# A change to a kernel

A Trainium2 kernel in Tile for eight cores. Each change is traced through the code before it is run; then its result is given, and at the end why.

## The inputs

From the reference program:

~~~python
D_MODEL = 1024
BATCH = 1
SEQ = 2048
DEPTH = 2
MEM_LEN = 256
MIX_W = D_MODEL
GROUP_W = MIX_W // 4
N_FOX_HEADS = 4
N_SB_HEADS = 4
N_MLA_HEADS = 4
N_MEM_HEADS = 4
HEAD_DIM = GROUP_W // 4
MLA_Q_RANK = 256
MLA_KV_RANK = 128
MLA_NOPE = HEAD_DIM
MLA_ROPE = 32
MLA_V = GROUP_W // N_MLA_HEADS
ROPE_THETA = 10000.0
BLOCK_Q = 128
LN_EPS = 1e-5
RMS_EPS = 1e-6
FOX_FORGET_BIAS_INIT = 3.0
DEEPNORM_ALPHA = (2 * DEPTH) ** 0.25
DEEPNORM_BETA = (8 * DEPTH) ** -0.25
SPLIT_SIZES = (GROUP_W, GROUP_W, GROUP_W, N_FOX_HEADS,
               GROUP_W, GROUP_W, GROUP_W,
               MLA_Q_RANK, MLA_KV_RANK, MLA_ROPE,
               GROUP_W,
               MIX_W)
IN_COLS = sum(SPLIT_SIZES)
kernel_name = 'hybrid_fox_stickbreak_mla_memory_deepnorm'
_drawn_inputs = setup_float32
def setup_float32(seed: int = 0) -> dict:
    key = jax.random.key(0)
    ks = jax.random.split(key, 18)
    f32 = jnp.float32
    nrm = lambda k, shape: jax.random.normal(k, shape, f32)
    return {
        'x': nrm(ks[0], (BATCH, SEQ, D_MODEL)),
        'mem': nrm(ks[1], (BATCH, MEM_LEN, D_MODEL)),
        'ln_in_g': 1.0 + 0.02 * nrm(ks[2], (D_MODEL,)),
        'ln_in_b': 0.02 * nrm(ks[3], (D_MODEL,)),
        'mem_ln_g': 1.0 + 0.02 * nrm(ks[4], (D_MODEL,)),
        'mem_ln_b': 0.02 * nrm(ks[5], (D_MODEL,)),
        'w_in': nrm(ks[6], (DEPTH, D_MODEL, IN_COLS)) * D_MODEL ** -0.5,
        'b_forget': FOX_FORGET_BIAS_INIT + 0.1 * nrm(ks[7], (DEPTH, N_FOX_HEADS)),
        'mla_q_norm_g': 1.0 + 0.02 * nrm(ks[8], (DEPTH, MLA_Q_RANK)),
        'w_mla_q_up': nrm(ks[9], (DEPTH, MLA_Q_RANK, N_MLA_HEADS * (MLA_NOPE + MLA_ROPE))) * MLA_Q_RANK ** -0.5,
        'mla_kv_norm_g': 1.0 + 0.02 * nrm(ks[10], (DEPTH, MLA_KV_RANK)),
        'w_mla_kv_up': nrm(ks[11], (DEPTH, MLA_KV_RANK, N_MLA_HEADS * (MLA_NOPE + MLA_V))) * MLA_KV_RANK ** -0.5,
        'w_mem_kv': nrm(ks[12], (DEPTH, D_MODEL, 2 * GROUP_W)) * D_MODEL ** -0.5,
        'w_out': nrm(ks[13], (DEPTH, MIX_W, D_MODEL)) * (MIX_W ** -0.5 * DEEPNORM_BETA),
        'ln_g': 1.0 + 0.02 * nrm(ks[14], (DEPTH, D_MODEL)),
        'ln_b': 0.02 * nrm(ks[15], (DEPTH, D_MODEL)),
    }
def setup_float32(seed=0):
    import zlib
    import numpy as np
    out = dict(_drawn_inputs(seed))
    spreads = {}
    factors = {'mem': 3.798,
     'ln_in_g': 2.77,
     'ln_in_b': 2.906,
     'mem_ln_g': 8.0,
     'mem_ln_b': 8.0,
     'b_forget': 64.0,
     'mla_q_norm_g': 8.0,
     'w_mla_q_up': 3.846,
     'mla_kv_norm_g': 8.0,
     'w_mla_kv_up': 3.198,
     'w_mem_kv': 3.494}
    for name, (base, spread) in spreads.items():
        noise = np.random.default_rng([zlib.crc32(name.encode()), seed]).standard_normal(out[name].shape)
        drawn = base * np.exp(spread * noise) if base else spread * noise
        out[name] = __import__('jax').numpy.asarray(drawn.astype(out[name].dtype))
    for name, factor in factors.items():
        out[name] = (out[name] * factor).astype(out[name].dtype)
    return out
def setup_inputs():
    return {k: jnp.asarray(v).astype(jnp.bfloat16) for k, v in setup_float32(0).items()}
~~~

## The kernel

This version passes the check below. Parts that the changes do not touch are left out, as marked.

~~~python
import numpy as np
from concourse import bass, mybir
F32 = mybir.dt.float32
F16 = mybir.dt.float16
BF = mybir.dt.bfloat16
AF = mybir.ActivationFunctionType
ALU = mybir.AluOpType
AX = mybir.AxisListType
GROUPS = [list(range(8))]
NEG = -1.0e30
ALPHA = 4 ** 0.25
MLA_SCALE = 96 ** -0.5
# ... lines 13 to 15 left out
def _tables():
    p = np.arange(128)
    R, m = p // 16, p % 16
    key = 8 * m + R
    tneg = np.where(key[:, None] >= key[None, :], -1.0, 0.0).astype(np.float16)
# ... lines 21 to 27 stand in the diff
        for s in range(2):
            for i in range(2):
                k = 8 * (m + 16 * i) + R
# ... lines 31 to 36 stand in the diff
    for c in range(8):
        pos = (8 * np.arange(256) + c).astype(np.float32)
        ang = (pos[None, :] * inv[:, None]).astype(np.float32)
        co, si = np.cos(ang), np.sin(ang)
        cs[c, 0] = np.tile(np.concatenate([co, co], 0), (4, 1))
        cs[c, 1] = np.tile(np.concatenate([-si, si], 0), (4, 1))
# ... lines 43 to 49 stand in the diff
    tneg_np, tri_np, m2_np, mt_np, cs_np = _tables()
    import ml_dtypes
    d_tneg = nc.inline_tensor(tneg_np, name="c_tneg")
    d_tri = nc.inline_tensor(tri_np, name="c_tri")
    d_m2 = nc.inline_tensor(m2_np, name="c_mtwo")
    d_mt = nc.inline_tensor(mt_np, name="c_mt")
    d_cs = nc.inline_tensor(cs_np, name="c_cs")
    eye = np.eye(128, dtype=np.float32)
    d_i32 = nc.inline_tensor(eye, name="c_eyef")
    d_i16 = nc.inline_tensor(eye.astype(np.float16), name="c_eyeh")
    d_ibf = nc.inline_tensor(eye.astype(ml_dtypes.bfloat16), name="c_eyeb")
    pid = nc.partition_id()
# ... lines 62 to 68 stand in the diff
        psp = es.enter_context(tc.psum_pool(name="psp", bufs=4))
        def ps_tile(dt=F32, n=512):
            return psp.tile([128, n], dt, tag="ps", name="ps")
        def big_tile():
            return big.tile([128, 1024], F32, tag="big", name="bigt")
        i32 = cp.tile([128, 128], F32, name="i32")
        i16 = cp.tile([128, 128], F16, name="i16")
        ibf = cp.tile([128, 128], BF, name="ibf")
        tneg = cp.tile([128, 128], F16, name="tneg")
        nones = cp.tile([128, 128], F16, name="nones")
# ... lines 79 to 95 stand in the diff
            src = ins[name_dram] if l is None else ins[name_dram][l]
            nc.scalar.dma_start(out=t[:, 0:n], in_=src.rearrange("(k p) -> p k", p=128), )
            f = cp.tile([128, 8], F32, name="lf_" + name_dram + str(l))
            nc.vector.tensor_copy(out=f[:, 0:n], in_=t[:, 0:n])
            return f
# ... lines 101 to 127 stand in the diff
        VM = pp.tile([128, 16, 260], F16, name="VM")
# ... lines 129 to 146 stand in the diff
                return PT[:, 0:2048].rearrange("p (t w) -> p t w", t=8)[:, 2 * j:2 * j + 2, 32 * j:256]
            return PT[:, 2048:3072].rearrange("p (t w) -> p t w", t=8)[:, 2 * j - 8:2 * j - 6, 32 * j - 128:128]
        def pt_blk(PT, t, b):
            if t < 8:
                return PT[:, t * 256 + b * 128:t * 256 + b * 128 + 128]
            return PT[:, 2048 + (t - 8) * 128:2048 + (t - 7) * 128]
        def next_pt():
# ... lines 154 to 192 stand in the diff
                ps = ps_tile()
                for b in range(2):
                    nc.tensor.transpose(out=ps[:, b * 128:(b + 1) * 128], in_=n[:, b, kt * 128:(kt + 1) * 128], identity=i32[:])
                nc.scalar.activation(out=hi[:, kt, :], in_=ps[:, 0:256], func=AF.Identity, bias=bb[:, kt:kt + 1], scale=g[:, kt:kt + 1])
                if lo is not None:
                    tmp = tp.tile([128, 256], F32, name="thl", bufs=1)
                    nc.vector.tensor_scalar(out=tmp[:], in0=ps[:, 0:256], scalar1=g[:, kt:kt + 1], scalar2=bb[:, kt:kt + 1], op0=ALU.mult, op1=ALU.add)
                    nc.vector.tensor_tensor(out=lo[:, kt, :], in0=tmp[:], in1=hi[:, kt, :], op=ALU.subtract)
        def projT(ps_ap, wv, c0, hs):
            n = 8 * len(hs)
            i = 0
            for hT in hs:
                for kt in range(8):
                    nc.tensor.matmul(ps_ap, lhsT=wv[:, kt, c0:c0 + 128], rhs=hT[:, kt, :], start=(i == 0), stop=(i == n - 1))
                    i += 1
        def projR(ps_ap, wv, n, hs, b):
            k = 8 * len(hs)
            i = 0
            for hT in hs:
                for kt in range(8):
                    nc.tensor.matmul(ps_ap, lhsT=hT[:, kt, b * 128:(b + 1) * 128], rhs=wv[:, kt, 0:n], start=(i == 0), stop=(i == k - 1))
                    i += 1
        def v4(ap, e=65):
            return ap.rearrange("p (h e) -> p h e", e=e)
# ... lines 217 to 220 left out
        def split_heads(ps, hi, lo, hp, scale, perm=False):
            for e in range(2):
                h = 2 * hp + e
                if perm:
                    nc.scalar.mul(out=aperm(hi[0:64, h, :]), in_=tperm(ps[64 * e:64 * e + 64, 0:256]), mul=scale)
                else:
                    nc.scalar.mul(out=hi[0:64, h, :], in_=ps[64 * e:64 * e + 64, 0:256], mul=scale)
            if lo is not None:
                hu = tp.tile([128, 256], F16, name="hu", bufs=1)
                nc.scalar.mul(out=hu[:], in_=ps[:, 0:256], mul=scale)
                lu = tp.tile([128, 256], F16, name="lu", bufs=1)
                nc.vector.scalar_tensor_tensor(out=lu[:], in0=ps[:, 0:256], scalar=scale, in1=hu[:], op0=ALU.mult, op1=ALU.subtract)
                for e in range(2):
                    nc.vector.tensor_copy(out=lo[0:64, 2 * hp + e, :], in_=lu[64 * e:64 * e + 64, :])
        def max_causal(h, Q, K, rows, mx):
            m1 = tp.tile([128, 1], F32, name="m1")
            for (qb, kb) in ((0, 0), (1, 0), (1, 1)):
                bt = big_tile()
                for c in range(2):
                    nc.tensor.matmul(bt[:, c * 512:(c + 1) * 512].rearrange("p (r t) -> p r t", t=8), lhsT=Q[0:rows, h, qb * 128:(qb + 1) * 128],
                                     rhs=K[0:rows, h, 1024 * c:1024 * c + 1024].rearrange("p (r t) -> p r t", t=16)[:, :, 8 * kb:8 * kb + 8], start=True, stop=True)
                if qb == 1 and kb == 0:
                    nc.vector.tensor_reduce(out=m1[:], in_=bt[:], axis=AX.X, op=ALU.max)
# ... lines 244 to 256 stand in the diff
                ps = ps_tile()
                pv = ps[:, 0:2 * W].rearrange("p (i w) -> p i w", i=2)
                nc.tensor.matmul(pv[:, :, 0:32], lhsT=ibf[:], rhs=mt[:, msk, :].rearrange("p (i w) -> p i w", i=2), start=True, stop=False, skip_group_check=True)
# ... lines 260 to 273 left out
        def pv_causal(h, PT, V):
            ps = ps_tile()
            for b in range(2):
                nt = 8 * (b + 1)
                for t in range(nt):
                    nc.tensor.matmul(ps[:, b * 128:b * 128 + 65], lhsT=pt_blk(PT, t, b), rhs=V[:, t, h * 65:(h + 1) * 65],
                                     start=(t == 0), stop=(t == nt - 1))
            return ps
        def gate_out(ps, col, mix, sg, norm=True):
            if norm:
                rz = tp.tile([128, 2], F32, name="rz")
# ... lines 285 to 291 stand in the diff
            offs.append(o)
            o += 256 - 32 * (t // 2)
        TOT = o
# ... lines 295 to 325 stand in the diff
            wKF = wslot(l, LCOLS["fk"], 256)
            wckv = wp.tile([128, 2080], BF, tag="w", name="w")
# ... lines 328 to 338 left out
            for s in range(2):
                for k in range(2):
                    dst = wqr[:, s, k, :].rearrange("p (h e) -> p h e", h=4)
                    src = wqu[:, k, 0:384].rearrange("p (h e) -> p h e", h=4)
                    if s == 0:
                        nc.gpsimd.tensor_copy(out=dst, in_=src[:, :, 64:96])
                    else:
                        nc.gpsimd.tensor_copy(out=dst[:, :, 0:16], in_=src[:, :, 80:96])
# ... lines 347 to 359 stand in the diff
                def bcast_v(sem, Vall, Vmine, acq, f=260):
                    for b in range(2):
                        bcast(sem, Vall[:, 8 * b:8 * b + 8, :], Vmine[:, b, :], "R (t m) f -> S (R m) t f", acq, sizes=dict(m=16))
# ... lines 363 to 372 left out
                for hp in range(2):
                    ps = ps_tile()
                    projT(ps[:, 0:256], wKF, hp * 128, hi_only)
                    split_heads(ps, KFm, None, hp, 1.0, perm=True)
                bcast(0, KF[0:64], KFm[0:64], "R p h f -> S p h R f", KF[0:64])
# ... lines 378 to 384 stand in the diff
                rr = tp.tile([128, 256], F32, name="rr", bufs=1)
                nc.vector.tensor_scalar(out=rr[:], in0=ps2[:, 0:256], scalar1=1.0 / 128, scalar2=1e-6, op0=ALU.mult, op1=ALU.add)
# ... lines 387 to 392 left out
                if split:
                    nc.vector.tensor_tensor(out=ckh[:, 1, :], in0=cn[:], in1=ckh[:, 0, :], op=ALU.subtract)
                ns = 2 if split else 1
                KMm = tp.tile([128, 2, 4, 256], F16, name="KMm", bufs=1)
# ... lines 397 to 403 stand in the diff
                for h in range(4):
                    nc.gpsimd.tensor_copy(out=aperm(KMm[64:96, 0, h, :]), in_=tperm(r1[64:96, :]))
                if split:
# ... lines 407 to 416 left out
                for b in range(2):
                    ps = ps_tile()
# ... lines 419 to 427 stand in the diff
                    ps = ps_tile()
                    projT(ps[:, 0:256], wKS, hp * 128, hi_only)
                    nc.scalar.copy(out=aperm(KSm[:, hp, :]), in_=tperm(ps[:, 0:256]))
                for b in range(2):
                    ps = ps_tile()
                    projR(ps[:, 0:256], wVS, 256, hi_only, b)
# ... lines 434 to 446 stand in the diff
                projT(ps[:, 0:256], wMQ, hp * 128, hs)
                split_heads(ps, QE, QEL if split else None, hp, 0.125)
            wQF = wslot(l, LCOLS["fq"], 256)
            for hp in range(2):
                ps = ps_tile()
                projT(ps[:, 0:256], wQF, hp * 128, hi_only)
# ... lines 453 to 459 stand in the diff
            ps2 = ps_tile()
            for k in range(2):
                nc.tensor.matmul(ps2[:, 0:256], lhsT=ones32[:], rhs=cs2[:, k, :], start=(k == 0), stop=(k == 1))
# ... lines 463 to 467 left out
            for k in range(2):
                cn = tp.tile([128, 256], F32, name="cn", bufs=1)
                nc.vector.scalar_tensor_tensor(out=cn[:], in0=psc[:, k * 512:k * 512 + 256], scalar=gq[l][:, k:k + 1], in1=rr[:], op0=ALU.mult, op1=ALU.mult)
# ... lines 471 to 477 stand in the diff
                    for k in range(2):
                        nc.tensor.matmul(ps_ap, lhsT=wap(k), rhs=cqh[:, s, k, :], start=(i == 0), stop=(i == 2 * ns - 1))
# ... lines 480 to 486 left out
            psu = ps_tile()
            qup(psu[:, 0:256], lambda k: wqr[:, 0, k, :])
# ... lines 489 to 495 stand in the diff
            hu = tp.tile([128, 256], F16, name="hu", bufs=1)
            nc.scalar.copy(out=hu[:], in_=r1[:])
# ... lines 498 to 505 left out
            for hp in range(2):
                ps = ps_tile()
# ... lines 508 to 545 stand in the diff
                for b in range(2):
                    for kt in range(2):
# ... lines 548 to 560 left out
            Fh = tp.tile([128, 2, 64], F16, name="Fh")
            nc.vector.tensor_scalar(out=Fh[:, 0, :], in0=Ft[:], scalar1=1.0 / 64, scalar2=None, op0=ALU.mult)
# ... lines 563 to 580 stand in the diff
                    tm.append((lambda t: KMf[0:96, h, t::16], QML[0:96, h, :]))
# ... lines 582 to 598 stand in the diff
                    if t == 14:
# ... lines 600 to 616 stand in the diff
                v = t[:, 0:2048].rearrange("p (k n) -> p k n", k=2)
                nc.sync.dma_start(out=v, in_=ins["w_out"][l, i * 256:(i + 1) * 256, :].rearrange("(k p) c -> p k c", p=128))
# ... lines 619 to 625 left out
            for b in range(2):
                bt = big_tile()
# ... lines 628 to 633 left out
            if l == 0:
                transpose_hl(n0, hT, None, g1, b1)
# ... lines 636 to 654 stand in the diff
~~~

## The check

Each version is built for the chip and then run in the instruction-level simulator with its race detector on. The run must end, and the outputs must be finite and agree with the reference within bounds. A version can fail by a data race, a semaphore race, a deadlock, NaN or inf, wrong values, a read of memory that it has not written, or a refusal by the build. The simulator fills memory that was never written with NaN and refuses most reads of bytes that still belong to an earlier tile. Tile gives a tile its slot at its first write; tiles of one tag take their slots in the order in which the code first writes them, while other ready work may be reordered; a deadlock over slots is found when the kernel is built. The race detector takes semaphore waits and drains, with what follows from them, as order. Queue order serves between TensorE's matmuls and transposes, except in the row-tile case below; on another engine it does not order a compute instruction's write after an earlier compute instruction's read, whatever the distance. It also counts as data races, when nothing orders them, two engines on one PSUM bank and 32-partition quadrant, reads included; two matmuls from different row tiles of one tiling mode into one bank and quadrant; and two Pool instructions in which different Q7 cores both read or both write the same 16 partitions, the cores being counted from each operand's start partition. A wait on an engine's compute instruction covers its earlier compute instructions. Most reads of SBUF or PSUM bytes last written under another tensor's name are refused, padding included.

## Change 1, to the kernel above

~~~diff
--- before.py
+++ after.py
@@ -21,7 +21,7 @@
     tri = np.where(key[:, None] <= key[None, :], 1.0, 0.0).astype(np.float32)
     mq = np.arange(128)
     m2 = np.zeros((8, 128, 8, 128), np.float32)
-    mt = np.zeros((8, 2, 128, 2, 32), np.float32)
+    mt = np.zeros((8, 3, 128, 2, 32), np.float32)
     for c in range(8):
         vis = (8 * np.arange(128)[None, None, :] + np.arange(8)[None, :, None]) <= (8 * mq[:, None, None] + c)
         m2[c] = np.where(vis, 0.0, NEG)
@@ -31,6 +31,8 @@
                 q = 8 * np.arange(32) + c
                 v = (k[:, None] <= q[None, :]) if s == 0 else (k[:, None] < q[None, :])
                 mt[c, s, :, i, :] = np.where(v, 0.0, NEG)
+                if s == 1:
+                    mt[c, 2, :, i, :] = v
     half = 16
     inv = (np.float32(10000.0) ** (-np.arange(half, dtype=np.float32) / np.float32(half))).astype(np.float32)
     cs = np.zeros((8, 2, 128, 256), np.float32)
@@ -43,7 +45,7 @@
     import ml_dtypes
     bf = ml_dtypes.bfloat16
     m2 = m2.reshape(8, 128, 8, 8, 16).transpose(0, 1, 2, 4, 3)
-    return tneg, tri, m2.reshape(8, 128, 1024).astype(bf), mt.reshape(8, 2, 128, 64).astype(bf), cs
+    return tneg, tri, m2.reshape(8, 128, 1024).astype(bf), mt.reshape(8, 3, 128, 64).astype(bf), cs
 def kernel(tc, ins, outs):
     nc = tc.nc
     out = outs[0]
@@ -62,7 +64,7 @@
     from contextlib import ExitStack
     with ExitStack() as es:
         cp = es.enter_context(tc.sbuf_pool(name="consts", bufs=1))
-        wp = es.enter_context(tc.sbuf_pool(name="weights", bufs=5))
+        wp = es.enter_context(tc.sbuf_pool(name="weights", bufs=6))
         pp = es.enter_context(tc.sbuf_pool(name="persist", bufs=1))
         tp = es.enter_context(tc.sbuf_pool(name="temps", bufs=2))
         big = es.enter_context(tc.psum_pool(name="big", bufs=2))
@@ -79,17 +81,17 @@
         tri = cp.tile([128, 128], F32, name="tri")
         ones32 = cp.tile([128, 128], F32, name="ones32")
         m2 = cp.tile([128, 1024], BF, name="m2")
-        mt = cp.tile([128, 2, 64], BF, name="mt")
+        mt = cp.tile([128, 3, 64], BF, name="mt")
         cosr = cp.tile([128, 256], F32, name="cosr")
         sinr = cp.tile([128, 256], F32, name="sinr")
         powe = cp.tile([128, 2], F32, name="powe")
         ones16c = cp.tile([128, 16], F32, name="ones16c")
+        d_row = nc.inline_tensor(np.full((1, 8192), 64.0, np.float16), name="c_row")
         xt = tp.tile([128, 2, 1024], BF, tag="fourA", name="xt", bufs=1)
-        memx = tp.tile([128, 2, 1024], BF, tag="fourB", name="memx", bufs=1)
+        memx = tp.tile([32, 1024], BF, tag="QL", name="memx", bufs=1)
         xv = ins["x"].rearrange("b (m c) d -> b c m d", c=8)
         for b in range(2):
             nc.sync.dma_start(out=xt[:, b, :], in_=xv[0, bass.ds(pid, 1), b * 128:(b + 1) * 128, :].rearrange("o p d -> (o p) d"))
-        nc.scalar.dma_start(out=memx[:], in_=ins["mem"][0].rearrange("(b p) d -> p b d", p=128))
         nc.scalar.dma_start(out=i32[:], in_=d_i32[:, :])
         def load_cols(name_dram, l, n=8):
             t = cp.tile([128, 8], BF, name="lc_" + name_dram + str(l))
@@ -101,27 +103,33 @@
         with nc.allow_non_contiguous_dma(reason="small vectors"):
             gin = load_cols("ln_in_g", None)
             bin_ = load_cols("ln_in_b", None)
-            gmem = load_cols("mem_ln_g", None)
-            bmem = load_cols("mem_ln_b", None)
-            g1 = load_cols("ln_g", 0)
-            b1 = load_cols("ln_b", 0)
-            gq = [load_cols("mla_q_norm_g", l, 2) for l in range(2)]
-            gkv = [load_cols("mla_kv_norm_g", l, 1) for l in range(2)]
-        for dst, src in ((i16, d_i16), (ibf, d_ibf), (tneg, d_tneg), (tri, d_tri)):
-            nc.scalar.dma_start(out=dst[:], in_=src[:, :])
-        nc.sync.dma_start(out=m2[:], in_=d_m2[bass.ds(pid, 1), :, :].rearrange("o p d -> (o p) d"))
-        nc.sync.dma_start(out=mt[:], in_=d_mt[bass.ds(pid, 1), :, :, :].rearrange("o s p d -> (o p) s d"))
-        nc.sync.dma_start(out=cosr[:], in_=d_cs[bass.ds(pid, 1), 0, :, :].rearrange("o p d -> (o p) d"))
-        nc.sync.dma_start(out=sinr[:], in_=d_cs[bass.ds(pid, 1), 1, :, :].rearrange("o p d -> (o p) d"))
+        nc.vector.memset(powe[:], -0.5)
+        nc.vector.memset(ones32[:], 1.0)
         nc.vector.memset(nones[:], -1.0)
-        nc.vector.memset(ones32[:], 1.0)
-        nc.vector.memset(powe[:], -0.5)
         nc.vector.memset(ones16c[:], 1.0)
+        memv = ins["mem"][0].rearrange("(k r i) d -> r k i d", k=2, r=8)
+        for k in range(2):
+            nc.sync.dma_start(out=memx[16 * k:16 * k + 16, :], in_=memv[bass.ds(pid, 1), k, :, :].rearrange("o i d -> (o i) d"))
         bfor = cp.tile([128, 2, 4], BF, name="bfor")
         for l in range(2):
             nc.scalar.dma_start(out=bfor[:, l, :], in_=ins["b_forget"][l:l + 1, :].to_broadcast([128, 4]))
+        def late_consts():
+            nonlocal gmem, bmem, g1, b1, gq, gkv
+            with nc.allow_non_contiguous_dma(reason="small vectors"):
+                gkv = [load_cols("mla_kv_norm_g", l, 1) for l in range(2)]
+                gmem = load_cols("mem_ln_g", None)
+                bmem = load_cols("mem_ln_b", None)
+                gq = [load_cols("mla_q_norm_g", l, 2) for l in range(2)]
+                g1 = load_cols("ln_g", 0)
+                b1 = load_cols("ln_b", 0)
+            nc.scalar.dma_start(out=cosr[:], in_=d_cs[bass.ds(pid, 1), 0, :, :].rearrange("o p d -> (o p) d"))
+            nc.scalar.dma_start(out=sinr[:], in_=d_cs[bass.ds(pid, 1), 1, :, :].rearrange("o p d -> (o p) d"))
+            for dst, src in ((i16, d_i16), (ibf, d_ibf), (tneg, d_tneg), (tri, d_tri)):
+                nc.scalar.dma_start(out=dst[:], in_=src[:, :])
+            nc.scalar.dma_start(out=m2[:], in_=d_m2[bass.ds(pid, 1), :, :].rearrange("o p d -> (o p) d"))
+            nc.scalar.dma_start(out=mt[:], in_=d_mt[bass.ds(pid, 1), :, :, :].rearrange("o s p d -> (o p) s d"))
+        gmem = bmem = g1 = b1 = gq = gkv = None
         KF = pp.tile([128, 4, 8, 256], F16, name="KF")
-        KM = pp.tile([128, 4, 8, 256], F16, name="KM")
         KS = pp.tile([128, 2, 8, 256], F16, name="KS")
         VF = pp.tile([128, 16, 260], F16, name="VF")
         VS = pp.tile([128, 16, 260], F16, name="VS")
@@ -129,18 +137,17 @@
         QF = pp.tile([128, 4, 256], F16, name="QF")
         QM = pp.tile([128, 4, 256], F16, name="QM")
         QE = pp.tile([128, 4, 256], F16, name="QE")
-        QEL = pp.tile([128, 4, 256], F16, name="QEL")
         QS = pp.tile([128, 4, 256], F16, name="QS")
-        KEs = [pp.tile([128, 4, 256], F16, name="KE%d" % i) for i in range(2)]
-        KEL = pp.tile([128, 4, 256], F16, name="KEL")
+        KEs = [pp.tile([128, 4, 8, 32], F16, name="KE%d" % i) for i in range(2)]
+        KEL = pp.tile([128, 4, 8, 32], F16, name="KEL")
         VEs = [pp.tile([128, 2, 260], F16, name="VE%d" % i) for i in range(2)]
         Vm = [pp.tile([128, 2, 260], F16, name="Vm" + s) for s in "fsm"]
         spg = pp.tile([128, 16, 4], F32, name="spg")
+        VEm = [pp.tile([32, 260], F16, name="VEm%d" % i) for i in range(2)]
         NPT = 2
         PTs = [pp.tile([128, 3072], F16, name="PT%d" % i) for i in range(NPT)]
         pt_i = [0]
         KFf = KF[:].rearrange("p h r m -> p h (r m)")
-        KMf = KM[:].rearrange("p h r m -> p h (r m)")
         KSf = KS[:].rearrange("p h r m -> p h (r m)")
         def pt_pair(PT, j):
             if j < 4:
@@ -154,39 +161,36 @@
             t = PTs[pt_i[0] % NPT]
             pt_i[0] += 1
             return t
-        for i in range(NPT):
-            nc.gpsimd.memset(PTs[i][:], 0.0)
-        for v in Vm + VEs:
-            nc.gpsimd.memset(v[:].rearrange("p b (h e) -> p b h e", e=65)[:, :, :, 64:65], 2.0)
-        nc.gpsimd.memset(QF[64:96, :, :], 0.0)
-        nc.gpsimd.memset(QF[64:66, :, :], 64.0)
-        nc.gpsimd.memset(QE[64:96, :, :], 0.0)
-        nc.gpsimd.memset(QEL[64:96, :, :], 0.0)
+        def late_memsets():
+            nc.gpsimd.memset(QS[:], 0.0)
+            for i in range(NPT):
+                nc.gpsimd.memset(PTs[i][:], 0.0)
+        for l in range(2):
+            nc.vector.memset(VEm[l][:].rearrange("p (h e) -> p h e", e=65)[:, :, 64:65], 2.0)
+        for v in Vm:
+            nc.vector.memset(v[:].rearrange("p b (h e) -> p b h e", e=65)[:, :, :, 64:65], 2.0)
+        nc.scalar.dma_start(out=KF[64:65].rearrange("o h r m -> o (h r m)"), in_=d_row[:, :])
         for KE in KEs:
-            nc.gpsimd.memset(KE[64:96, :, :], 0.0)
-            nc.gpsimd.memset(KE[96:97, :, :], 64.0)
-        nc.gpsimd.memset(KEL[64:96, :, :], 0.0)
-        nc.gpsimd.memset(KF[64:96, :, :, :], 0.0)
-        nc.gpsimd.memset(KF[96:97, :, :, :], 64.0)
-        nc.gpsimd.memset(KM[96:97, :, :, :], 64.0)
-        nc.gpsimd.memset(QS[:], 0.0)
+            nc.scalar.dma_start(out=KE[64:65].rearrange("o h r m -> o (h r m)"), in_=d_row[:, 0:1024])
+        for i in range(2):
+            nc.scalar.dma_start(out=QF[65 + i:66 + i].rearrange("o h m -> o (h m)"), in_=d_row[:, 0:1024])
         def wslot(l, c0, n, eng=None):
             t = wp.tile([128, 2080], BF, tag="w", name="w")
             v = t[:, 0:8 * n].rearrange("p (k n) -> p k n", k=8)
             (eng or nc.sync).dma_start(out=v, in_=ins["w_in"][l, :, c0:c0 + n].rearrange("(k p) c -> p k c", p=128))
             return v
-        def ln_norm(src, dst):
+        def ln_norm(src, dst, P=128, nb=2):
             mv = tp.tile([128, 2, 2], F32, name="mv")
-            for b in range(2):
+            for b in range(nb):
                 st = tp.tile([128, 2, 6], F32, name="st")
                 for i in range(2):
-                    nc.vector.bn_stats(out=st[:, i, :], in_=src[:, b, i * 512:(i + 1) * 512])
-                nc.vector.bn_aggr(out=mv[:, b, :], in_=st[:])
+                    nc.vector.bn_stats(out=st[0:P, i, :], in_=src[:, b, i * 512:(i + 1) * 512])
+                nc.vector.bn_aggr(out=mv[0:P, b, :], in_=st[0:P])
             rs = tp.tile([128, 2], F32, name="rs")
-            nc.gpsimd.tensor_scalar(out=rs[:], in0=mv[:, :, 1], scalar1=1e-5, scalar2=None, op0=ALU.add)
-            nc.gpsimd.tensor_tensor(out=rs[:], in0=rs[:], in1=powe[:], op=ALU.pow)
-            for b in range(2):
-                nc.vector.tensor_scalar(out=dst[:, b, :], in0=src[:, b, :], scalar1=mv[:, b, 0:1], scalar2=rs[:, b:b + 1],
+            nc.gpsimd.tensor_scalar(out=rs[0:P, 0:nb], in0=mv[0:P, 0:nb, 1], scalar1=1e-5, scalar2=None, op0=ALU.add)
+            nc.gpsimd.tensor_tensor(out=rs[0:P, 0:nb], in0=rs[0:P, 0:nb], in1=powe[0:P, 0:nb], op=ALU.pow)
+            for b in range(nb):
+                nc.vector.tensor_scalar(out=dst[:, b, :], in0=src[:, b, :], scalar1=mv[0:P, b, 0:1], scalar2=rs[0:P, b:b + 1],
                                         op0=ALU.subtract, op1=ALU.mult)
         def transpose_hl(n, hi, lo, g, bb):
             for kt in range(8):
@@ -244,13 +248,13 @@
                 else:
                     nc.vector.tensor_tensor_reduce(out=bt[:], in0=bt[:], in1=m2[:], scale=1.0, scalar=(-3.0e38 if qb == 0 else m1[:]),
                                                    op0=ALU.add, op1=ALU.max, accum_out=mx[:, qb:qb + 1])
-        def put_row(mx2, Q, h):
+        def put_row(mx2, Q, h, rp):
             ms = tp.tile([128, 2], F16, name="ms")
             nc.vector.tensor_scalar(out=ms[:], in0=mx2, scalar1=-1.0 / 64.0, scalar2=None, op0=ALU.mult)
             ps = ps_tile()
             for b in range(2):
                 nc.tensor.matmul(ps[:, b * 128:(b + 1) * 128], lhsT=ms[:, b:b + 1].to_broadcast([128, 128]), rhs=i16[:], start=True, stop=True)
-            nc.vector.tensor_copy(out=Q[96:97, h, :], in_=ps[96:97, 0:256])
+            nc.vector.tensor_copy(out=Q[rp:rp + 1, h, :], in_=ps[rp:rp + 1, 0:256])
         def st_pairs(h, terms, msk, PT, func=AF.Exp, extra=None, outf=None):
             for j in range(8):
                 W = 256 - 32 * j
@@ -285,7 +289,7 @@
                 nc.vector.reciprocal(out=rz[:], in_=ps[:, 0:256].rearrange("p (b e) -> p b e", b=2)[:, :, 64])
             for b in range(2):
                 nc.vector.scalar_tensor_tensor(out=mix[:, b, col:col + 64], in0=ps[:, b * 128:b * 128 + 64], scalar=(rz[:, b:b + 1] if norm else 0.5),
-                                               in1=sg[:, b, col:col + 64], op0=ALU.mult, op1=ALU.mult)
+                                               in1=sg[:, b, col % 256:col % 256 + 64], op0=ALU.mult, op1=ALU.mult)
         offs = []
         o = 0
         for t in range(16):
@@ -295,31 +299,51 @@
         n0 = pp.tile([128, 2, 1024], F32, name="n0")
         hT = pp.tile([128, 8, 256], F16, name="hT")
         hTl = tp.tile([128, 8, 256], F16, tag="hl", name="hTl", bufs=1)
-        memP = tp.tile([128, 2, 8, 256], F16, tag="sg", name="memP", bufs=1)
-        memT, memTl = memP[:, 0], memP[:, 1]
-        mn = tp.tile([128, 2, 1024], F32, tag="big18", name="mn", bufs=1)
         ln_norm(xt, n0)
         transpose_hl(n0, hT, hTl, gin, bin_)
-        ln_norm(memx, mn)
-        transpose_hl(mn, memT, memTl, gmem, bmem)
+        late_consts()
+        def mem_kv(bcast, KEm, KEmL):
+            mn = tp.tile([32, 1, 1024], F32, tag="mix", name="mn", bufs=1)
+            ln_norm(memx[:].rearrange("p (o d) -> p o d", o=1), mn, P=32, nb=1)
+            mT = tp.tile([128, 2, 8, 32], F16, name="mT", bufs=1)
+            ps = ps_tile()
+            for kt in range(8):
+                nc.tensor.transpose(out=ps[:, kt * 32:(kt + 1) * 32], in_=mn[:, 0, kt * 128:(kt + 1) * 128], identity=i32[0:32, 0:32])
+            tmp = tp.tile([128, 256], F32, name="thl", bufs=1)
+            for kt in range(8):
+                nc.vector.tensor_scalar(out=tmp[:, kt * 32:(kt + 1) * 32], in0=ps[:, kt * 32:(kt + 1) * 32], scalar1=gmem[:, kt:kt + 1], scalar2=bmem[:, kt:kt + 1], op0=ALU.mult, op1=ALU.add)
+            nc.scalar.copy(out=mT[:, 0].rearrange("p k m -> p (k m)"), in_=tmp[:])
+            nc.vector.tensor_tensor(out=mT[:, 1].rearrange("p k m -> p (k m)"), in0=tmp[:], in1=mT[:, 0].rearrange("p k m -> p (k m)"), op=ALU.subtract)
+            for l in range(2):
+                wmk = wp.tile([128, 2080], BF, tag="w", name="w")[:, 0:2048].rearrange("p (k n) -> p k n", k=8)
+                wmv = wp.tile([128, 2080], BF, tag="w", name="w")[:, 0:2048].rearrange("p (k n) -> p k n", k=8)
+                nc.sync.dma_start(out=wmk, in_=ins["w_mem_kv"][l, :, 0:256].rearrange("(k p) c -> p k c", p=128))
+                nc.sync.dma_start(out=wmv, in_=ins["w_mem_kv"][l, :, 256:512].rearrange("(k p) c -> p k c", p=128))
+                nn = 2 if l == 0 else 1
+                for cg in range(2):
+                    ps = ps_tile()
+                    for i in range(nn):
+                        for kt in range(8):
+                            nc.tensor.matmul(ps[:, 0:32], lhsT=wmk[:, kt, cg * 128:(cg + 1) * 128], rhs=mT[:, i, kt, :], start=(i == 0 and kt == 0), stop=(i == nn - 1 and kt == 7))
+                    for e in range(2):
+                        src = ps[64 * e:64 * e + 64, 0:32].rearrange("p (k a) -> p a k", k=2)
+                        hi = KEm[0:64, l, 2 * cg + e, :].rearrange("p (a k) -> p a k", k=2)
+                        nc.scalar.copy(out=hi, in_=src)
+                        if l == 0:
+                            nc.vector.tensor_tensor(out=KEmL[0:64, 2 * cg + e, :].rearrange("p (a k) -> p a k", k=2), in0=src, in1=hi, op=ALU.subtract)
+                ps = ps_tile()
+                for kt in range(8):
+                    nc.tensor.matmul(ps[0:32, 0:256], lhsT=mT[:, 0, kt, :], rhs=wmv[:, kt, :], start=(kt == 0), stop=(kt == 7))
+                nc.vector.tensor_copy(out=v4(VEm[l][:])[:, :, 0:64], in_=ps[0:32, 0:256].rearrange("p (h e) -> p h e", e=64))
+            for l in range(2):
+                bcast(4, KEs[l][0:64], KEm[0:64, l], "R p h f -> S p h R f", KEs[l][0:64])
+                bcast(4, VEs[l][:], VEm[l][:], "R (k m) f -> S (R m) k f", VEs[l][:], sizes=dict(m=16))
+            bcast(4, KEL[0:64], KEmL[0:64], "R p h f -> S p h R f", KEL[0:64])
+        KEm = pp.tile([128, 2, 4, 32], F16, name="KEm")
+        KEmL = pp.tile([128, 4, 32], F16, name="KEmL")
         for l in range(2):
             split = l == 0
-            wmk = wp.tile([128, 2080], BF, tag="w", name="w")[:, 0:2048].rearrange("p (k n) -> p k n", k=8)
-            wmv = wp.tile([128, 2080], BF, tag="w", name="w")[:, 0:2048].rearrange("p (k n) -> p k n", k=8)
-            nc.sync.dma_start(out=wmk, in_=ins["w_mem_kv"][l, :, 0:256].rearrange("(k p) c -> p k c", p=128))
-            nc.sync.dma_start(out=wmv, in_=ins["w_mem_kv"][l, :, 256:512].rearrange("(k p) c -> p k c", p=128))
-            mems = [memT, memTl] if split else [memT]
-            for hp in range(2):
-                ps = ps_tile()
-                projT(ps[:, 0:256], wmk, hp * 128, mems)
-                split_heads(ps, KEs[l], KEL if split else None, hp, 1.0)
-            for b in range(2):
-                ps = ps_tile()
-                projR(ps[:, 0:256], wmv, 256, [memT], b)
-                nc.vector.tensor_copy(out=v4(VEs[l][:, b, :])[:, :, 0:64], in_=ps[:, 0:256].rearrange("p (h e) -> p h e", e=64))
-        for l in range(2):
-            split = l == 0
-            KE, VE = KEs[l], VEs[l]
+            KE, VE = KEs[l][:].rearrange("p h r m -> p h (r m)"), VEs[l]
             hs = [hT, hTl] if split else [hT]
             hi_only = [hT]
             wVF = wslot(l, LCOLS["fv"], 260)
@@ -347,13 +371,17 @@
                         nc.gpsimd.tensor_copy(out=dst[:, :, 16:32], in_=src[:, :, 64:80])
             wVS = wslot(l, LCOLS["sv"], 256)
             wKS = wslot(l, LCOLS["sk"], 256)
-            KML = None
-            if split:
-                KML = tp.tile([128, 4, 8, 256], F16, tag="big18", name="KML", bufs=1)
-                KMLf = KML[:].rearrange("p h r m -> p h (r m)")
-            shared = [KF[0:64], KM[0:96], KS[:], VF[:], VS[:], VM[:], spg[:]] + ([KML[0:96]] if split else [])
+            U = tp.tile([128, 18432], F16, tag="U", name="U", bufs=1)
+            KM = U[:, 0:8192].rearrange("p (h r m) -> p h r m", h=4, r=8)
+            KML = U[:, 8192:16384].rearrange("p (h r m) -> p h r m", h=4, r=8)
+            KMf = U[:, 0:8192].rearrange("p (h f) -> p h f", h=4)
+            KMLf = U[:, 8192:16384].rearrange("p (h f) -> p h f", h=4)
+            nc.scalar.dma_start(out=KM[96:97].rearrange("o h r m -> o (h r m)"), in_=d_row[:, :])
+            shared = [KF[0:64], KS[:], VF[:], VS[:], VM[:], spg[:], U[0:96, 0:16384 if split else 8192]]
+            if l == 0:
+                shared += [KEs[0][0:64], KEs[1][0:64], VEs[0][:], VEs[1][:], KEL[0:64]]
             waits = []
-            with tc.collective(replica_groups=GROUPS, shared_outs=shared, sems=4) as cc:
+            with tc.collective(replica_groups=GROUPS, shared_outs=shared, sems=5) as cc:
                 def bcast(sem, dst, src, pat, acq, **kw):
                     inc = cc.remote_dma_broadcast_einops(dst, src, remote_sem=cc.sems[sem], repeat=pat, **kw)
                     waits.append((sem, inc, acq))
@@ -378,7 +406,7 @@
                 bcast_v(0, VF, Vm[0], VF[:])
                 ps = ps_tile()
                 projT(ps[:, 0:256], wckv, 0, hs)
-                cs = tp.tile([128, 256], F32, name="csq", bufs=1)
+                cs = tp.tile([128, 256], F32, tag="csq", name="csq", bufs=1)
                 nc.scalar.square(out=cs[:], in_=ps[:, 0:256])
                 ps2 = ps_tile()
                 nc.tensor.matmul(ps2[:, 0:256], lhsT=ones32[:], rhs=cs[:], start=True, stop=True)
@@ -397,7 +425,7 @@
                 psr = ps_tile()
                 projT(psr[:, 0:256], wckv, 128, hs)
                 r1 = tp.tile([128, 256], F32, name="r1", bufs=1)
-                r2 = tp.tile([128, 256], F32, name="r2", bufs=1)
+                r2 = tp.tile([128, 256], F32, tag="csq", name="r2", bufs=1)
                 nc.vector.tensor_tensor(out=r1[64:96, :], in0=psr[64:96, 0:256], in1=cosr[64:96, :], op=ALU.mult)
                 nc.vector.tensor_tensor(out=r2[64:96, :], in0=psr[96:128, 0:256], in1=sinr[96:128, :], op=ALU.mult)
                 nc.vector.tensor_tensor(out=r1[64:96, :], in0=r1[64:96, :], in1=r2[64:96, :], op=ALU.add)
@@ -419,9 +447,9 @@
                     for i in range(ns):
                         nc.tensor.matmul(ps[:, 0:256].rearrange("p (h e) -> p h e", h=4), lhsT=ckh[:, i, b * 128:(b + 1) * 128], rhs=wv_ap, start=(i == 0), stop=(i == ns - 1))
                     nc.vector.tensor_copy(out=v4(Vm[2][:, b, :])[:, :, 0:64], in_=ps[:, 0:256].rearrange("p (h e) -> p h e", e=64))
-                bcast(1, KM[0:96], KMm[0:96, 0], "R p h f -> S p h R f", KM[0:96])
+                bcast(1, KM[0:96], KMm[0:96, 0], "R p h f -> S p h R f", U[0:96, 0:8192])
                 if split:
-                    bcast(1, KML[0:96], KMm[0:96, 1], "R p h f -> S p h R f", KML[0:96])
+                    bcast(1, KML[0:96], KMm[0:96, 1], "R p h f -> S p h R f", U[0:96, 8192:16384])
                 bcast_v(2, VM, Vm[2], VM[:])
                 KSm = tp.tile([128, 2, 256], F16, name="KSm", bufs=1)
                 for hp in range(2):
@@ -434,13 +462,20 @@
                     nc.vector.tensor_copy(out=v4(Vm[1][:, b, :])[:, :, 0:64], in_=ps[:, 0:256].rearrange("p (h e) -> p h e", e=64))
                 bcast(3, KS[:], KSm[:], "R p h f -> S p h R f", KS[:])
                 bcast_v(3, VS, Vm[1], VS[:])
-                for s in range(4):
+                if l == 0:
+                    mem_kv(bcast, KEm, KEmL)
+                    late_memsets()
+                last_send = cc.last_trigger
+                for s in range(5 if l == 0 else 4):
                     tot = sum(i for q, i, a in waits if q == s)
                     acq = []
                     for q, i, a in waits:
-                        if q == s and not any(a is z for z in acq):
+                        if q == s and not any(str(a) == str(z) for z in acq):
                             acq.append(a)
                     cc.wait_inc(cc.sems[s], tot, acquire=acq)
+            QEL = tp.tile([128, 4, 256], F16, tag="QL", name="QEL", bufs=1)
+            nc.vector.memset(QE[64:65, :, :], 0.0)
+            nc.vector.memset(QF[64:65, :, :], 0.0)
             wMQ = wslot(l, LCOLS["mq"], 256)
             for hp in range(2):
                 ps = ps_tile()
@@ -453,7 +488,7 @@
                 split_heads(ps, QF, None, hp, 0.125)
             wCQ = wslot(l, LCOLS["cq"], 256)
             psc = big_tile()
-            cs2 = tp.tile([128, 2, 256], F32, name="cs2", bufs=1)
+            cs2 = tp.tile([128, 2, 256], F32, tag="sgc", name="cs2", bufs=2)
             for k in range(2):
                 projT(psc[:, k * 512:k * 512 + 256], wCQ, k * 128, hs)
                 nc.scalar.square(out=cs2[:, k, :], in_=psc[:, k * 512:k * 512 + 256])
@@ -471,7 +506,7 @@
                 nc.scalar.copy(out=cqh[:, 0, k, :], in_=cn[:])
                 if split:
                     nc.vector.tensor_tensor(out=cqh[:, 1, k, :], in0=cn[:], in1=cqh[:, 0, k, :], op=ALU.subtract)
-            QML = tp.tile([128, 4, 256], F16, name="QML", bufs=1)
+            QML = tp.tile([128, 4, 256], F16, tag="QL2", name="QML", bufs=1)
             def qup(ps_ap, wap):
                 i = 0
                 for s in range(ns):
@@ -489,7 +524,7 @@
             pss = ps_tile()
             qup(pss[:, 0:256], lambda k: wqr[:, 1, k, :])
             r1 = tp.tile([128, 256], F32, name="r1", bufs=1)
-            r2 = tp.tile([128, 256], F32, name="r2", bufs=1)
+            r2 = tp.tile([128, 256], F32, tag="csq", name="r2", bufs=1)
             nc.vector.scalar_tensor_tensor(out=r1[:], in0=psu[:, 0:256], scalar=MLA_SCALE, in1=cosr[:], op0=ALU.mult, op1=ALU.mult)
             nc.vector.scalar_tensor_tensor(out=r2[:], in0=pss[:, 0:256], scalar=MLA_SCALE, in1=sinr[:], op0=ALU.mult, op1=ALU.mult)
             nc.vector.tensor_tensor(out=r1[:], in0=r1[:], in1=r2[:], op=ALU.add)
@@ -508,38 +543,41 @@
                 projT(ps[:, 0:256], wQS, hp * 128, hi_only)
                 for e in range(2):
                     nc.scalar.mul(out=QS[64 * e:64 * e + 64, 2 * hp + e, :], in_=ps[64 * e:64 * e + 64, 0:256], mul=0.125)
-            sg = tp.tile([128, 2, 1024], F32, tag="sg", name="sg", bufs=1)
-            for c in range(4):
+            def gate(c):
+                sg = tp.tile([128, 2, 256], F32, tag="sgc", name="sg", bufs=2)
                 wG = wslot(l, LCOLS["gate"] + 256 * c, 256)
                 for b in range(2):
                     ps = ps_tile()
                     projR(ps[:, 0:256], wG, 256, hi_only, b)
                     th = tp.tile([128, 256], F32, name="th", bufs=1)
                     nc.scalar.activation(out=th[:], in_=ps[:, 0:256], func=AF.Tanh, scale=0.5)
-                    nc.vector.scalar_tensor_tensor(out=sg[:, b, c * 256:(c + 1) * 256], in0=th[:], scalar=1.0, in1=ps[:, 0:256], op0=ALU.add, op1=ALU.mult)
+                    nc.vector.scalar_tensor_tensor(out=sg[:, b, :], in0=th[:], scalar=1.0, in1=ps[:, 0:256], op0=ALU.add, op1=ALU.mult)
+                return sg
             gB = tp.tile([128, 2, 1024], BF, tag="fourA", name="gB", bufs=1)
             gsrc = (ins["ln_in_g"], ins["ln_in_b"]) if l == 0 else (ins["ln_g"][0], ins["ln_b"][0])
             for i in range(2):
                 nc.scalar.dma_start(out=gB[:, i, :], in_=gsrc[i].rearrange("(o d) -> o d", o=1).to_broadcast([128, 1024]))
-            for b in range(2):
-                nc.gpsimd.tensor_tensor(out=n0[:, b, :], in0=n0[:, b, :], in1=gB[:, 0, :], op=ALU.mult)
-                nc.gpsimd.tensor_tensor(out=n0[:, b, :], in0=n0[:, b, :], in1=gB[:, 1, :], op=ALU.add)
-            mix = tp.tile([128, 2, 1024], F16, name="mix", bufs=1)
+            with tc.issue_after(last_send.ins):
+                for b in range(2):
+                    nc.gpsimd.tensor_tensor(out=n0[:, b, :], in0=n0[:, b, :], in1=gB[:, 0, :], op=ALU.mult)
+                    nc.gpsimd.tensor_tensor(out=n0[:, b, :], in0=n0[:, b, :], in1=gB[:, 1, :], op=ALU.add)
+            mix = tp.tile([128, 2, 1024], F16, tag="mix", name="mix", bufs=1)
+            sg = gate(3)
             mxe = tp.tile([128, 2, 4], F32, name="mxe")
             for b in range(2):
                 bt = big_tile()
                 for h in range(4):
-                    nc.tensor.matmul(bt[:, h * 256:(h + 1) * 256], lhsT=QE[0:96, h, b * 128:(b + 1) * 128], rhs=KE[0:96, h, :], start=True, stop=True)
+                    nc.tensor.matmul(bt[:, h * 256:(h + 1) * 256], lhsT=QE[0:65, h, b * 128:(b + 1) * 128], rhs=KE[0:65, h, :], start=True, stop=True)
                 nc.vector.tensor_reduce(out=mxe[:, b, :], in_=bt[:].rearrange("p (h k) -> p h k", h=4), axis=AX.X, op=ALU.max)
             for h in range(4):
-                put_row(mxe[:, :, h], QE, h)
+                put_row(mxe[:, :, h], QE, h, 64)
                 ps = ps_tile()
                 for kt in range(2):
-                    tm = [(KE[0:97], QE[0:97])]
+                    tm = [(KE[0:65], QE[0:65])]
                     if split:
-                        tm += [(KE[0:96], QEL[0:96]), (KEL[0:96], QE[0:96])]
+                        tm += [(KE[0:64], QEL[0:64]), (KEL[0:64].rearrange("p h r m -> p h (r m)"), QE[0:64])]
                     for i, (k_, q_) in enumerate(tm):
-                        nc.tensor.matmul(ps[:, kt * 256:(kt + 1) * 256], lhsT=k_[:, h, kt * 128:(kt + 1) * 128], rhs=q_[:, h, :], start=(i == 0), stop=(i == len(tm) - 1))
+                        nc.tensor.matmul(ps[:, kt * 256:(kt + 1) * 256], lhsT=k_[:, h, kt::2], rhs=q_[:, h, :], start=(i == 0), stop=(i == len(tm) - 1))
                 PE_ = tp.tile([128, 2, 256], F16, name="PE_")
                 nc.scalar.activation(out=PE_[:], in_=ps[:].rearrange("p (k q) -> p k q", k=2), func=AF.Exp)
                 po = ps_tile()
@@ -563,18 +601,20 @@
             nc.vector.scalar_tensor_tensor(out=Fh[:, 1, :], in0=Ft[:], scalar=1.0 / 64, in1=Fh[:, 0, :], op0=ALU.mult, op1=ALU.subtract)
             for i in range(2):
                 for h in range(4):
-                    nc.sync.dma_start(out=KFf[64 + i:65 + i, h, :].rearrange("o (p t) -> o p t", t=16), in_=Fh[:, i, h * 16:(h + 1) * 16])
+                    (nc.sync if h % 2 else nc.scalar).dma_start(out=KFf[65 + i:66 + i, h, :].rearrange("o (p t) -> o p t", t=16), in_=Fh[:, i, h * 16:(h + 1) * 16])
+            sg = gate(0)
             for h in range(4):
                 mx = tp.tile([128, 2], F32, name="mx")
-                max_causal(h, QF, KFf, 66, mx)
-                put_row(mx[:], QF, h)
+                max_causal(h, QF, KFf, 67, mx)
+                put_row(mx[:], QF, h, 64)
                 PT = next_pt()
-                st_pairs(h, [(lambda t: KFf[0:97, h, t::16], QF[0:97, h, :])], 0, PT)
+                st_pairs(h, [(lambda t: KFf[0:67, h, t::16], QF[0:67, h, :])], 0, PT)
                 gate_out(pv_causal(h, PT, VF), h * 64, mix, sg)
+            sg = gate(2)
             for h in range(4):
                 mx = tp.tile([128, 2], F32, name="mx")
                 max_causal(h, QM, KMf, 96, mx)
-                put_row(mx[:], QM, h)
+                put_row(mx[:], QM, h, 96)
                 PT = next_pt()
                 tm = [(lambda t: KMf[0:97, h, t::16], QM[0:97, h, :])]
                 if split:
@@ -582,17 +622,24 @@
                     tm.append((lambda t: KMLf[0:96, h, t::16], QM[0:96, h, :]))
                 st_pairs(h, tm, 0, PT)
                 gate_out(pv_causal(h, PT, VM), 512 + h * 64, mix, sg)
-            for h in range(4):
-                hp = h // 2
-                SA = tp.tile([128, 2, 1, TOT], F16, tag="big18", name="SA", bufs=1)
-                for j in range(8):
-                    nc.gpsimd.memset(SA[:, 1, :, offs[2 * j + 1]:offs[2 * j + 1] + 32], 0.0)
-                for e in range(1):
-                    tm = [(lambda t: KSf[:, hp, t::16], QS[:, h, :])]
-                    st_pairs(h, tm, 1, None, func=AF.Softplus,
-                             outf=lambda j: SA[:, 0, e, offs[2 * j]:offs[2 * j] + 2 * (256 - 32 * j)].rearrange("p (i w) -> p i w", i=2))
-                for t in range(14, -1, -1):
-                    j = t // 2
+            sg = gate(1)
+            U2 = tp.tile([128, 18432], F16, tag="U", name="U", bufs=1)
+            SA = U2[:].rearrange("p (s h f) -> p s h f", s=2, h=4)
+            for j in range(8):
+                nc.gpsimd.memset(SA[:, 1, :, offs[2 * j + 1]:offs[2 * j + 1] + 32], 0.0)
+            for j in range(7, -1, -1):
+                W = 256 - 32 * j
+                for h in range(4):
+                    ps = ps_tile()
+                    for i in range(2):
+                        nc.tensor.matmul(ps[:, i * W:(i + 1) * W], lhsT=KSf[:, h // 2, 2 * j + i::16], rhs=QS[:, h, 32 * j:256], start=True, stop=True)
+                    nc.scalar.activation(out=SA[:, 0, h, offs[2 * j]:offs[2 * j] + 2 * W], in_=ps[:, 0:2 * W], func=AF.Softplus)
+                for i in range(2):
+                    ap = SA[:, 0, :, offs[2 * j + i]:offs[2 * j + i] + 32]
+                    nc.vector.tensor_tensor(out=ap, in0=ap, in1=mt[:, 2, 32 * i:32 * i + 32].unsqueeze(1).to_broadcast([128, 4, 32]), op=ALU.mult)
+                for t in (2 * j + 1, 2 * j):
+                    if t == 15:
+                        continue
                     j1 = (t + 1) // 2
                     W1 = 256 - 32 * j1
                     dst = SA[:, 1, :, offs[t] + 32 * (j1 - j):offs[t] + 32 * (j1 - j) + W1]
@@ -600,17 +647,17 @@
                         nc.vector.tensor_copy(out=dst, in_=SA[:, 0, :, offs[15]:offs[15] + W1])
                     else:
                         nc.vector.tensor_tensor(out=dst, in0=SA[:, 1, :, offs[t + 1]:offs[t + 1] + W1], in1=SA[:, 0, :, offs[t + 1]:offs[t + 1] + W1], op=ALU.add)
-                for e in range(1):
-                    PT = next_pt()
-                    def extra(t, j):
-                        W = 256 - 32 * j
-                        r = [(tneg[:], SA[:, 0, e, offs[t]:offs[t] + W])]
-                        if t < 15:
-                            r.append((nones[:], SA[:, 1, e, offs[t]:offs[t] + W]))
-                        return r
-                    tm = [(lambda t: KSf[:, hp, t::16], QS[:, h, :])]
-                    st_pairs(h, tm, 1, PT, extra=extra)
-                    gate_out(pv_causal(h, PT, VS), 256 + h * 64, mix, sg, norm=False)
+            for h in range(4):
+                PT = next_pt()
+                def extra(t, j):
+                    W = 256 - 32 * j
+                    r = [(tneg[:], SA[:, 0, h, offs[t]:offs[t] + W])]
+                    if t < 15:
+                        r.append((nones[:], SA[:, 1, h, offs[t]:offs[t] + W]))
+                    return r
+                tm = [(lambda t: KSf[:, h // 2, t::16], QS[:, h, :])]
+                st_pairs(h, tm, 1, PT, extra=extra)
+                gate_out(pv_causal(h, PT, VS), 256 + h * 64, mix, sg, norm=False)
             wO = []
             for i in range(4):
                 t = wp.tile([128, 2080], BF, tag="w", name="w")
@@ -636,19 +683,20 @@
         gB = tp.tile([128, 2, 1024], BF, tag="fourA", name="gB", bufs=1)
         for i, nm in enumerate(("ln_g", "ln_b")):
             nc.scalar.dma_start(out=gB[:, i, :], in_=ins[nm][1:2, :].to_broadcast([128, 1024]))
-        ob = tp.tile([128, 2, 1024], BF, tag="fourB", name="ob", bufs=1)
+        ob = tp.tile([128, 2, 1024], BF, tag="mix", name="ob", bufs=1)
         for b in range(2):
             nc.vector.tensor_tensor(out=n0[:, b, :], in0=n0[:, b, :], in1=gB[:, 0, :], op=ALU.mult)
             nc.vector.tensor_tensor(out=ob[:, b, :], in0=n0[:, b, :], in1=gB[:, 1, :], op=ALU.add)
         ov = out.rearrange("b (m c) d -> b m c d", c=8)
         kf_bf = KF[:].rearrange("p h r m -> p (h r m)").rearrange("p (r f) -> p r f", r=8).bitcast(BF)
-        km_bf = KM[:].rearrange("p h r m -> p (h r m)").rearrange("p (r f) -> p r f", r=8).bitcast(BF)
+        U3 = tp.tile([128, 18432], F16, tag="U", name="U", bufs=1)
+        km_bf = U3[:, 0:8192].rearrange("p (r f) -> p r f", r=8).bitcast(BF)
         dsts = [kf_bf, km_bf]
-        with tc.collective(replica_groups=GROUPS, shared_outs=[KF[:], KM[:]], sems=2) as cc:
+        with tc.collective(replica_groups=GROUPS, shared_outs=[KF[:], U3[:, 0:8192]], sems=2) as cc:
             incs = []
             for b in range(2):
                 incs.append(cc.remote_dma_broadcast_einops(dsts[b], ob[:, b, :], remote_sem=cc.sems[b], repeat="R p f -> S p R f"))
             for b in range(2):
-                cc.wait_inc(cc.sems[b], incs[b], acquire=[(KF, KM)[b][:]])
+                cc.wait_inc(cc.sems[b], incs[b], acquire=[KF[:] if b == 0 else U3[:, 0:8192]])
         for b in range(2):
             nc.sync.dma_start(out=ov[0, b * 128:(b + 1) * 128, :, :], in_=dsts[b])
~~~

### Trace

1. Hunks in order.
- `mt` grows to [128,3,64]; plane 2 is a 0/1 mask.
- "weights" goes from 5 to 6 slots.
- `memx` shrinks to [32,1024] under tag "QL"; constants move into `late_consts`, some onto the scalar queue.
- KM leaves the persistent pool; KE/KEL become [128,4,8,32]; `VEm` is new.
- Bias rows move: 96 to 64 for F and E, Fh to 65 and 66; `d_row` fills the 64.0 rows.
- `ln_norm` and `put_row` gain arguments; `gate_out` indexes `col % 256`.
- Memory K/V is computed 32 rows per core and broadcast on sem 4 of 5.
- Tag "U" (18432 F16) holds KM/KML, then SA, then the output buffer.
- "csq", "sgc" and "mix" are shared tags; `gate(c)` is per group.
- Stick-breaking does all four heads together.

2. Space. Freed bytes per partition: fourB 4096, KM 16384, big18 16384 (KML was its largest), sg 8192, QEL 2048, cs2 2048, one r2 1024: 50176. Added: U 36864, one w slot 4160, sgc 2×2048, QL 2048, VEm 2×520, KEm 512, KEmL 256, mT 1024, mt 128: 50128. Rounding 520 up to 544 adds 48, giving exactly 50176. Growth is zero at worst, and the earlier version fitted.

3. Are the F rows consistent? KF 0..63 come from the broadcast, 64 from `d_row` (4·8·256 = 8192 elements), 65 and 66 from the Fh DMAs. QF 65 and 66 are DMAed as 64.0 and row 64 is zeroed by `nc.vector.memset(QF[64:65, :, :], 0.0)` in each layer. `max_causal(..., 67, ...)` therefore sees 0·64 in row 64, and `put_row` then writes -mx/64 for that head only. Layer 1 clears layer 0's leftover. Partition 64 is a quadrant start; 65 and 66 are written by DMA only. All 67 rows have writers.

4. E and M rows. QE[64:65] is zeroed per layer and KE[64:65] gets 1024 elements = 4·8·32. The low terms use rows 0:64, so QEL and KEL row 64 is never read. QM still uses row 96, against `KM[96:97]`, which is refilled after each new U. `KMf[0:97]` has 96 remote rows and that one.

5. Memory key order. Core r loads rows 128k+16r+i into partition 16k+i. The transpose is [32,128] to [128,32] with `i32[0:32, 0:32]`, 8×32 = 256 columns, always row tile 0. `src` is read as (k a) and written as (a k), so the flat key is 32r+2a+k. `kt::2` gives position 16r+a, memory row 128kt+16r+a. V goes by "R (k m) f -> S (R m) k f", m=16: partition 16R+m, plane k, row 128k+16R+m. Keys and values agree. The ones column 2.0 is in VEm before its broadcast.

6. Does that V broadcast step partitions in a later dim? The Trainium skill warns that an SBUF-side DMA whose non-leading dim steps partitions mis-addresses. The retained `bcast_v` asks the same helper for "R (t m) f -> S (R m) t f" with m=16, the same split with t=8. The body of `cc.remote_dma_broadcast_einops` is not shown, but the new call adds no new kind of split.

7. The low part: `tensor_tensor(out=KEmL[0:64...], in0=src, in1=hi, subtract)` takes PSUM at partition 0 or 64 and SBUF at 0. The Trainium skill's start-quadrant restriction concerns two SBUF inputs, and it permits one PSUM tensor input. Here there is one of each.

8. Semaphores. Layer 0 sends five broadcasts on sem 4 (two K, two V, KEL) and sums their increments; layer 1 waits on 0..3 only, with no sends on 4. All destinations are in `shared`. The acquire list merges by `str(a)`; the two U halves differ in offset, though how an AP prints is not shown.

9. Slots. "QL": memx is last read in `ln_norm` inside `mem_kv`, before QEL's first write. "mix": mn, mix, mix, ob are in code order. "csq": cs is read by the ones32 matmul before r2; r2 reads only 64:96 in the collective. "sgc": cs2 slot 0, gate 3 slot 1, gate 0 slot 0 after cs2, gate 2 slot 1 after the memory heads, gate 1 slot 0 after the fox heads. Each release precedes in code. In "U", KM/KML's last readers are the MLA heads, before SA's first memset. The four `mem_kv` weight tiles follow uses of earlier ones; no holder waits on a later tile.

10. Stick-breaking. TOT = 2·(256+...+32) = 2304, and 18432/8 = 2304. j=7: W=32, t=15 is skipped, t=14 copies SA0[15]. j=6: t=13 writes 32 columns at offset 32, its first 32 being memset; t=12 writes 64. j=0: t=1 writes 224 after a zeroed 32, t=0 writes 256. Every SA1 column that `extra` reads has a writer. The two matmuls at W=256 fill exactly 512 columns.

11. Is masking after Softplus equal? Formerly NEG gave 0 before it; now plane 2 multiplies the first 32 columns of both tiles. Only those columns were masked. Logits have a spread near ten, so neither Softplus nor F16 yields inf to make inf·0. The final score pass still adds mask plane 1.

12. Initialisation. QS and PT memsets are traced before QS.mul and `next_pt`. `late_consts` sets gmem, gkv and the rest through `nonlocal` before their uses; gin, i32 and powe are early. Gate columns 768+64h, 64h, 512+64h and 256+64h all reduce to 64h, matching gates 3, 0, 2 and 1 (the memory call's column is left out).

13. `late_consts` uses `bass.ds(pid, 1)` on the scalar queue, and `cc.last_trigger` feeds `issue_after`. The definitions are not printed; the edge runs from an earlier send to later n0 work, so it makes no cycle.

14. Forecast: no fault follows from the printed lines. The riskiest new access is the reuse of U by remote writes and SA; the `shared` entry `U[0:96, ...]` and one-slot tag order close it. Remaining doubt lies in the pid on scalar and the mixed-partition subtract. A pass is expected.

Verdict before the run: it passes the check (chance of passing: 77 in 100).

### Result

The version passed the check.

## Why change 1 passed

A near version read memory that it had not written, or went out of bounds:

~~~text
concourse.bass_interp.WorkerFailure: Worker process crashed during simulation: 5 (exit code 1), 6 (exit code 1)
Worker 5 raised RuntimeError: Attempt to read data for sbuf tensor VEm0_172 (id: 44) accessed memory that's partially uninitialized
(The other workers' errors are in this exception's `raised`, and on stderr.)
~~~

From that version to this one:

~~~diff
--- before.py
+++ after.py
@@ -163,9 +163,9 @@
             return t
         def late_memsets():
-            for l in range(2):
-                nc.vector.memset(VEm[l][:].rearrange("p (h e) -> p h e", e=65)[:, :, 64:65], 2.0)
             nc.gpsimd.memset(QS[:], 0.0)
             for i in range(NPT):
                 nc.gpsimd.memset(PTs[i][:], 0.0)
+        for l in range(2):
+            nc.vector.memset(VEm[l][:].rearrange("p (h e) -> p h e", e=65)[:, :, 64:65], 2.0)
         for v in Vm:
             nc.vector.memset(v[:].rearrange("p b (h e) -> p b h e", e=65)[:, :, :, 64:65], 2.0)
~~~

The ones column of `VEm` is where this could most easily have broken. `mem_kv` writes only `v4(VEm[l][:])[:, :, 0:64]`, so column 64 of each 65-wide head has one other writer, the memset of 2.0. `bcast(4, VEs[l][:], VEm[l][:], ...)` then reads all 260 columns.

In this version the memset stands in the `for l in range(2)` loop just before `for v in Vm:`, traced well ahead of the collective. The broadcast's read therefore depends on it.

In the near version the same memset stood in `late_memsets()`, which runs after `mem_kv(bcast, KEm, KEmL)`. The read came first in program order, so no earlier write of column 64 existed for it to depend on. The message, "sbuf tensor VEm0_172 ... partially uninitialized", names that tile, and the only lines that differ move this memset. Two rules make the fault: Tile orders a read after writes traced before it, and the simulator refuses most reads of unwritten bytes, this broadcast's among them. QS and PT may stay late, since `nc.scalar.mul(out=QS[...])` and `next_pt()` follow `late_memsets()`.

The trace in hindsight. The forecast was right. Step 5 decided it: "The ones column 2.0 is in VEm before its broadcast", though it quotes no line and step 14 ranks U as riskier.

Step 10's "Every SA1 column that `extra` reads has a writer" is right, and its j=0 detail "t=1 writes 224 after a zeroed 32" agrees with offset 32 and W1=224.

Steps 6, 8 and 13 rest on code not shown: the body of `cc.remote_dma_broadcast_einops`, how an AP prints, `last_trigger`. The pass settles in the simulator the doubts on pid on the scalar queue and the mixed-partition subtract; neither is run on a chip.

To carry over. When a change makes a locally filled tile the source of a broadcast, check that every byte sent, constant columns included, is written in code before the send; initialisation deferred to a late helper must still precede the first read.
